# A change to a kernel

A Trainium2 kernel in raw Bass. Each change is traced through the code before it is run; then its result is given, and at the end why.

## The inputs

From the reference program:

~~~python
D_MODEL = 1024
BATCH = 1
SEQ = 256
DEPTH = 1
HEAD_DIM = 64
N_Q_HEADS = 8
N_KV_HEADS = 2
Q_PER_KV = N_Q_HEADS // N_KV_HEADS
ATTN_WIDTH = N_Q_HEADS * HEAD_DIM
KV_WIDTH = N_KV_HEADS * HEAD_DIM
WINDOW = 128
ATT_BLOCK = 128
CHUNK = 128
N_SG_GROUPS = 8
SG_GROUP_DIM = 64
SG_WIDTH = N_SG_GROUPS * SG_GROUP_DIM
SPLIT_SIZES = (ATTN_WIDTH, KV_WIDTH, KV_WIDTH, SG_WIDTH, SG_WIDTH, D_MODEL, D_MODEL)
IN_WIDTH = sum(SPLIT_SIZES)
SPLIT_POINTS = tuple(int(v) for v in np.cumsum(SPLIT_SIZES)[:-1])
N_EXPERTS = 32
TOP_K = 4
D_EXPERT = D_MODEL
SWIGLU_LIMIT = 7.0
SWIGLU_ALPHA = 1.702
MOE_BLOCK = 256
NORM_EPS = 1e-6
kernel_name = 'hybrid_gmlp_swa_sink_moe_block'
_drawn_inputs = setup_inputs
def setup_inputs(seed: int = 0) -> dict:
    key = jax.random.key(seed)
    ks = jax.random.split(key, 28)
    L, D, E, I = DEPTH, D_MODEL, N_EXPERTS, D_EXPERT
    nrm = lambda k, shape, s: jax.random.normal(k, shape, jnp.float32) * s
    gain = lambda k, shape: 1.0 + 0.05 * jax.random.normal(k, shape, jnp.float32)
    return {
        'x': nrm(ks[0], (BATCH, SEQ, D), 1.0),
        'c': nrm(ks[1], (BATCH, D), 1.0),
        'w_mod': nrm(ks[2], (L, D, 6 * D), D ** -0.5),
        'b_mod': nrm(ks[3], (L, 6 * D), 0.02),
        'g_pre_mix': gain(ks[4], (L, D)),
        'g_post_mix': gain(ks[5], (L, D)),
        'w_in': nrm(ks[6], (L, D, IN_WIDTH), D ** -0.5),
        'b_in': nrm(ks[7], (L, IN_WIDTH), 0.02),
        'attn_sinks': nrm(ks[8], (L, N_Q_HEADS), 0.5),
        'sg_ln_g': gain(ks[9], (L, SG_WIDTH)),
        'sg_ln_b': nrm(ks[10], (L, SG_WIDTH), 0.02),
        'sg_w': nrm(ks[11], (L, N_SG_GROUPS, CHUNK, CHUNK), CHUNK ** -0.5),
        'sg_b': gain(ks[12], (L, N_SG_GROUPS, CHUNK)),
        'w_br_attn': nrm(ks[13], (L, ATTN_WIDTH, D), ATTN_WIDTH ** -0.5),
        'w_br_sg': nrm(ks[14], (L, SG_WIDTH, D), SG_WIDTH ** -0.5),
        'w_out': nrm(ks[15], (L, D, D), D ** -0.5),
        'b_out': nrm(ks[16], (L, D), 0.02),
        'g_pre_ffn': gain(ks[17], (L, D)),
        'g_post_ffn': gain(ks[18], (L, D)),
        'w_router': nrm(ks[19], (L, D, E), D ** -0.5),
        'b_router': nrm(ks[20], (L, E), 0.01),
        'w_mlp1': nrm(ks[21], (L, E, D, 2 * I), D ** -0.5),
        'b_mlp1': nrm(ks[22], (L, E, 2 * I), 0.02),
        'w_mlp2': nrm(ks[23], (L, E, I, D), I ** -0.5),
        'b_mlp2': nrm(ks[24], (L, E, D), 0.02),
    }
def setup_inputs(seed=0):
    import zlib
    import numpy as np
    out = dict(_drawn_inputs(seed))
    spreads = {}
    factors = {'b_mlp1': 5.979, 'b_mlp2': 8.0}
    for name, (base, spread) in spreads.items():
        noise = np.random.default_rng([zlib.crc32(name.encode()), seed]).standard_normal(out[name].shape)
        drawn = base * np.exp(spread * noise) if base else spread * noise
        out[name] = __import__('jax').numpy.asarray(drawn.astype(out[name].dtype))
    for name, factor in factors.items():
        out[name] = (out[name] * factor).astype(out[name].dtype)
    return out
~~~

## The kernel

This version passes the check below. Parts that the changes do not touch are left out, as marked.

~~~python
from contextlib import ExitStack
import numpy as np
import concourse.bass as bass
import concourse.mybir as mybir
F32 = mybir.dt.float32
I32 = mybir.dt.int32
ACT = mybir.ActivationFunctionType
ALU = mybir.AluOpType
AX = mybir.AxisListType
P = 128
SEQ, D = 256, 1024
TT = SEQ // P
KT = D // P
# ... lines 14 to 22 stand in the diff
FRONT_SLOTS = 3
FAR = 1.0e30
MASKED = -1.0e30
# ... lines 26 to 29 left out
def layer_program(nc, t, out):
    ctx = ExitStack()
    with ctx:
        def sb(name, shape, dt=F32):
            return ctx.enter_context(nc.sbuf_tensor(name, shape, dt))
        def sem(name):
            return ctx.enter_context(nc.semaphore(name))
        W = sb("weight_slots", [P, SLOTS, KT, D])
        h2 = sb("h2", [P, TT, D])
        ident = sb("ident", [P, P])
        slot_iota = sb("slot_iota", [P, SEQ])
        b1q = sb("b1q", [P, HALF])
        posx = sb("posx", [P, TT, EXPERTS])
# ... lines 43 to 62 stand in the diff
            n = int(np.prod(dims))
            a = front[:, place[0]:place[0] + n]
            place[0] += n
            assert place[0] <= FRONT_SLOTS * PIECE, place[0]
# ... lines 67 to 72 left out
        xn = fb(TT, D)
        at = place[0] - 2 * TT * D
        pT = front[:, at:at + 24 * P].rearrange("p (i q) -> p i q", i=24)
        at = place[0]
# ... lines 77 to 79 left out
        uT = fb(4, SEQ)
        v_sg = fb(TT, SGW)
        wT = fb(GROUPS, P)
        rows = front[:, at:at + 4 * D].rearrange("p (r n) -> p r n", r=4)
        gate_sig = fb(16, SEQ)
        at = place[0]
        L1 = fb(HEADS, 2 * P)
# ... lines 87 to 94 stand in the diff
        sg_rows = front[:, at:at + GROUPS * P].rearrange("p (g s) -> p g s", g=GROUPS)
        dist = fb(2 * P)
        ln_g, ln_b, bias_vsg = fb(SGW), fb(SGW), fb(SGW)
        bias_v = fb(P)
        bias_out = fb(D)
# ... lines 100 to 111 left out
        sumsq_y, rstd_y = fcols(TT), fcols(TT)
        sumsq_x1, rstd_x1 = fcols(TT), fcols(TT)
# ... lines 114 to 124 left out
        def scols(*dims):
            n = int(np.prod(dims))
            sm[0] += n
            assert sm[0] <= 384
# ... lines 129 to 134 stand in the diff
        work = scols(TT, EXPERTS)
        top, negtop, rank, gsum = scols(TT), scols(TT), scols(TT), scols(TT)
        blocks_f = scols(EXPERTS)
        sumsq_f, rstd_f = scols(TT), scols(TT)
        banks = ctx.enter_context(nc.psum_tensor("banks", [P, 8, 512], F32))
# ... lines 140 to 150 stand in the diff
        dve_step, act_step, pool_step = sem("dve_step"), sem("act_step"), sem("pool_step")
        sq_ready, xn_ready, xnT_full = sem("sq_ready"), sem("xn_ready"), sem("xnT_full")
        cact_ready, csig_ready = sem("cact_ready"), sem("csig_ready")
# ... lines 154 to 161 stand in the diff
            "scores_full", "logits_ready", "probs_exp", "probs_ready"))
        negm_ready, sink_exp = sem("negm_ready"), sem("sink_exp")
        pT_full, pT_evac = sem("pT_full"), sem("pT_evac")
        att_full, att_evac = sem("att_full"), sem("att_evac")
        vsg_biased, vsg_gelu, vsg_ready, v_ready = map(sem, (
            "vsg_biased", "vsg_gelu", "vsg_ready", "v_ready"))
        mix_full, ysg_ready = sem("mix_full"), sem("ysg_ready")
        mod_rows_ready, rowb_full, rowb_evac = map(sem, (
            "mod_rows_ready", "rowb_full", "rowb_evac"))
        br_full, merged_ready = sem("br_full"), sem("merged_ready")
        y_full, y_biased, ysq_ready = sem("y_full"), sem("y_biased"), sem("ysq_ready")
        x1_ready, x1sq_ready, h2_ready = sem("x1_ready"), sem("x1sq_ready"), sem("h2_ready")
        h2T_full, h2T_evac = sem("h2T_full"), sem("h2T_evac")
        logits_full, lg_ready = sem("logits_full"), sem("lg_ready")
        negtop_ready, gexp_ready, chosen_ready = map(sem, (
            "negtop_ready", "gexp_ready", "chosen_ready"))
        pos_full, gates_ready, gT_full, gT_ready = map(sem, (
# ... lines 179 to 186 stand in the diff
            sem, ("gather_full", "xturn_full", "gm_full", "g_full", "l_full", "aturn_full",
                  "res_full", "combined"))
        reloaded, fsq_ready, out_ready, out_done = map(sem, (
# ... lines 190 to 201 left out
        row_back = W[:, 0, TT, :]
        y_out = W[:, 1, 0:TT, :]
        fsq_scratch = W[:, 1, TT:2 * TT, :]
        sq_scratch = gate_sig.rearrange("p g s -> p (g s)")[:, 0:TT * D].rearrange(
            "p (t n) -> p t n", t=TT)
        piece_done = [(mod_full, 1), (mod_full, 2), (z_full, 11), (z_full, 17), (z_full, 25),
                      (z_full, 31), (mod_full, 3), (mod_full, 4), (mod_full, 5), (mod_full, 6),
                      (br_full, KT), (y_full, 2 * TT)]
        block = ctx.enter_context(nc.Block())
        @block.sync
        def _(sp):
            for n in range(FRONT_PIECES):
# ... lines 214 to 219 stand in the diff
                    a = (n - IN_PIECES[0]) * D
                    b = min(a + D, IN_W)
                    sp.dma_start(W[:, s, :, 0:b - a], w_in[:, :, a:b]).then_inc(slot_full[s], 16)
                elif n in MOD_LATE:
                    a = (n - MOD_LATE[0] + 2) * D
                    sp.dma_start(W[:, s], w_mod[:, :, a:a + D]).then_inc(slot_full[s], 16)
                elif n == BR_PIECE:
                    sp.dma_start(W[:, s, 0:4], w_br_attn).then_inc(slot_full[s], 16)
                    sp.dma_start(W[:, s, 4:8], w_br_sg).then_inc(br_sg_full, 16)
                else:
                    sp.dma_start(W[:, s], w_out).then_inc(slot_full[s], 16)
            def load(e, half, used, value):
                s = 3 * half
                if used is not None:
                    sp.wait_ge(g_full, value)
                sp.dma_start(W[:, s], w1[e, :, :, 0:D]).then_inc(slot_full[s], 16)
                if used is not None:
                    sp.wait_ge(l_full, value)
                sp.dma_start(W[:, s + 1], w1[e, :, :, D:2 * D]).then_inc(slot_full[s + 1], 16)
                if used is not None:
                    sp.wait_ge(res_full, value)
                sp.dma_start(W[:, s + 2], w2[e]).then_inc(slot_full[s + 2], 16)
            sp.wait_ge(*piece_done[FRONT_PIECES - 3])
            sp.dma_start(W[:, 0], w1[0, :, :, 0:D]).then_inc(slot_full[0], 16)
            sp.wait_ge(*piece_done[FRONT_PIECES - 2])
            sp.dma_start(W[:, 1], w1[0, :, :, D:2 * D]).then_inc(slot_full[1], 16)
            sp.wait_ge(*piece_done[FRONT_PIECES - 1])
            sp.dma_start(W[:, 2], w2[0]).then_inc(slot_full[2], 16)
            sp.wait_ge(x1_ready, TT)
            sp.dma_start(park[:, 0:TT * D], x_sb.rearrange("p t n -> p (t n)")).then_inc(parked, 16)
            sp.wait_ge(rowb_evac, 4)
            sp.dma_start(park[:, TT * D:(TT + 1) * D], rows[:, 3, :]).then_inc(parked, 16)
            sp.wait_ge(parked, 32)
            sp.wait_ge(front_done, 1)
            load(1, 1, None, None)
            sp.wait_ge(table_ready, 1)
            used = sp.alloc_register("blocks_used")
            sp.reg_mov(used, 1)
            with sp.Fori(1, EXPERTS // 2) as i:
                for half in range(2):
                    n = sp.value_load(nblk[0:1, bass.ds(2 * i - 2 + half, 1)],
                                      min_val=1, max_val=MAX_BLOCKS)
# ... lines 262 to 265 left out
            sp.wait_ge(g_full, sp.snap(used))
            sp.dma_start(W[:, 0, 0:TT + 1, :].rearrange("p k n -> p (k n)"),
                         park).then_inc(reloaded, 16)
            for m in range(TT):
                sp.wait_ge(out_ready, m + 1)
                sp.dma_start(out_dram[:, m, :], y_out[:, m, :]).then_inc(out_done, 16)
            sp.wait_ge(out_done, 16 * TT)
        @block.gpsimd
        def _(pool):
            g = nc.gpsimd
            g.memset(ident[:], 0.0).then_inc(pool_step, 1)
# ... lines 277 to 290 left out
            g.iota(slot_iota[:], [[1, SEQ]], base=0, channel_multiplier=0,
                   allow_small_or_imprecise_dtypes=True).then_inc(consts_ready, 1)
            g.iota(revidx, [[-1, EXPERTS]], base=EXPERTS, channel_multiplier=0,
                   allow_small_or_imprecise_dtypes=True).then_inc(consts_ready, 1)
# ... lines 295 to 306 stand in the diff
                act.dma_start(x_sb[:, m, :], x_dram[:, m, :]).then_inc(x_in, 16)
            b_in = t["b_in"]
            vec_loads = [
                (V_C, 8, t["c"]), (V_GPREMIX, 8, t["g_pre_mix"]),
                (V_BQ, 4, b_in[:, 0:512]), (V_BK, 1, b_in[:, 512:640]),
                (V_BU, 4, b_in[:, 768:1280]), (V_BG, 16, b_in[:, 1792:3840])]
# ... lines 313 to 320 stand in the diff
                             (bias_router, t["b_router"]), (sink8, t["attn_sinks"])):
                act.dma_start(dst, src.to_broadcast([P, src.shape[1]])).then_inc(cols_in, 16)
            for half in range(2):
                act.dma_start(sg_bias[half * HD:(half + 1) * HD],
                              t["sg_b"].rearrange("l (j h) t -> (l h) j t", h=2)[half:half + 1]
                              .to_broadcast([HD, 4, P])).then_inc(cols_in, 16)
            act.dma_start(wr, t["w_router"][0].rearrange("(k p) e -> p k e", p=P)).then_inc(cols_in, 16)
# ... lines 328 to 333 stand in the diff
                             accum_out=sumsq[:, m:m + 1]).then_inc(sq_ready, 1)
            def root(n, dst):
                act.wait_ge(root_in, n + 1)
                s.activation(dst, dst, ACT.Sqrt).then_inc(root_out, 1)
            root(0, rstd)
            act.wait_ge(z_full, 1)
            s.copy(vecT[:, 0:V_ROWS], banks[:, 0, 0:V_ROWS]).then_inc(z_evac, 1)
            act.wait_ge(z_evac, 1)
            s.activation(csig, vecT[:, V_C:V_C + KT], ACT.Sigmoid).then_inc(csig_ready, 1)
# ... lines 343 to 347 left out
            act.wait_ge(modT_full, 1)
# ... lines 349 to 357 left out
            def z_tile(r, dst, width, func, bias):
                act.wait_ge(z_full, r + 1)
                src = banks[:, r % 3, 0:width]
                if bias is None:
                    s.copy(dst, src).then_inc(z_evac, 1)
                else:
                    s.activation(dst, src, func, bias=bias).then_inc(z_evac, 1)
# ... lines 365 to 379 left out
            s.copy(kT_swapped[HD:P, :], kT[0:HD, :]).then_inc(k_swapped, 1)
# ... lines 381 to 392 left out
            root(1, ln_rstd)
            for j in range(2, 16):
                gate_tile(j)
            for r in range(3):
                act.wait_ge(pT_full, r + 1)
# ... lines 398 to 406 stand in the diff
                act.wait_ge(rowb_full, i + 1)
                act.wait_ge(ysg_ready, 1)
                for j, r in enumerate(((0, 2), (1, 3))[i]):
                    s.copy(rows[:, r, :], bigf[:, j * D:(j + 1) * D]).then_inc(rowb_evac, 1)
            for m in range(TT):
# ... lines 412 to 423 stand in the diff
            s.copy(lgT, banks[0:EXPERTS, 0, 0:SEQ]).then_inc(lgT_ready, 1)
            act.wait_ge(negtop_ready, 1)
            for m in range(TT):
                last = s.activation(gates[:, m, :], lg[:, m, :], ACT.Exp, bias=negtop[:, m:m + 1])
            last.then_inc(gexp_ready, 1)
            act.wait_ge(gT_full, 1)
            s.copy(gT.rearrange("p t q -> p (t q)"),
                   banks[0:EXPERTS, 3, 0:SEQ]).then_inc(gT_ready, 1)
            for done in (xg_evac, xgT_ready, sig_ready, actT_ready):
                act.sem_inc(done, 1)
# ... lines 434 to 460 stand in the diff
                    act.reg_add(blk, blk, 1)
            total = act.snap(blk)
# ... lines 463 to 471 stand in the diff
            steps = [0]
            def link(ins):
                steps[0] += 1
                ins.then_inc(dve_step, 1)
                dve.wait_ge(dve_step, steps[0])
            roots = [0]
            def rstd_of(dst, sq, n):
                link(v.tensor_scalar(dst, sq, 1.0 / n, EPS, ALU.mult, ALU.add))
                v.reciprocal(dst, dst).then_inc(root_in, 1)
                roots[0] += 1
                dve.wait_ge(root_out, roots[0])
            dve.wait_ge(sq_ready, TT)
            rstd_of(rstd, sumsq, D)
            for m in range(TT):
                v.tensor_scalar(xn[:, m, :], x_sb[:, m, :], rstd[:, m:m + 1], None,
                                ALU.mult).then_inc(xn_ready, 1)
# ... lines 488 to 494 stand in the diff
                                   in1=vecT[:, V_GPREMIX:V_GPREMIX + KT],
                                   op0=ALU.add, op1=ALU.mult).then_inc(mod_ready, 1)
            dve.wait_ge(mod_ready, 2)
            dve.wait_ge(xnT_full, 1)
            for k in range(KT // 2):
                last = v.tensor_scalar(hT[:, k, :], bigf[:, k * SEQ:(k + 1) * SEQ], A1[:, k:k + 1],
                                       modT[:, k:k + 1], ALU.mult, ALU.add)
# ... lines 502 to 507 left out
            def logits(b, L, src, dist_b):
# ... lines 509 to 517 left out
                v.tensor_scalar(negm[:, b, :], mx[:, b, :], -0.125, None,
                                ALU.mult).then_inc(negm_ready, 1)
# ... lines 520 to 523 left out
            def probs(b, L, width):
# ... lines 525 to 528 left out
                v.tensor_tensor(L, L, den[:, b, :].unsqueeze(2).to_broadcast([P, HEADS, width]),
                                ALU.mult).then_inc(probs_ready, 1)
# ... lines 531 to 542 left out
            for m in range(TT):
                link(v.tensor_scalar(v_sg[:, m, :], v_sg[:, m, :], mv[:, m, 0:1],
                                     ln_rstd[:, m:m + 1], ALU.subtract, ALU.mult))
                link(v.tensor_tensor(v_sg[:, m, :], v_sg[:, m, :], ln_g, ALU.mult))
# ... lines 547 to 550 left out
            link(v.tensor_tensor(
                ysgT.rearrange("p j (b q) -> p j b q", b=2),
# ... lines 553 to 559 stand in the diff
            dve.sem_inc(mod_evac, 1)
            v.tensor_tensor(mod_late[lo, 0, :], mod_late[lo, 0, :], post_rows[lo, 0, :],
                            ALU.mult).then_inc(mod_rows_ready, 1)
            dve.wait_ge(mod_full, 6)
            link(v.tensor_tensor(mod_late[:, 1, :], mod_late[:, 1, :], mod_ps, ALU.add))
            v.scalar_tensor_tensor(out=mod_late[lo, 1, :], in0=mod_late[lo, 1, :], scalar=1.0,
                                   in1=post_rows[lo, 1, :], op0=ALU.add, op1=ALU.mult)
            v.tensor_tensor(mod_late[hi, 1, :], mod_late[hi, 1, :], post_rows[hi, 1, :],
                            ALU.mult).then_inc(mod_rows_ready, 1)
            for n in range(KT):
# ... lines 570 to 572 left out
                src = banks[:, n % 3, :]
                v.tensor_tensor(mT[:, n, :], src[:, 0:SEQ], gate_sig[:, n, :],
                                ALU.mult).then_inc(dve_step, 1)
                v.tensor_tensor(branch, src[:, SEQ:2 * SEQ], gate_sig[:, 8 + n, :],
                                ALU.mult).then_inc(dve_step, 1)
# ... lines 578 to 603 stand in the diff
            dve.wait_ge(logits_full, 1)
            v.tensor_tensor(lg, banks[:, 1, 0:TT * EXPERTS].rearrange("p (t e) -> p t e", t=TT),
                            bias_router.unsqueeze(1).to_broadcast([P, TT, EXPERTS]),
                            ALU.add).then_inc(lg_ready, 1)
            dve.wait_ge(lg_ready, 1)
            dve.sem_inc(front_done, 1)
            link(v.tensor_copy(work, lg))
            wide = [P, TT, EXPERTS]
            for r in range(TOP_K):
                link(v.tensor_reduce(top, work, AX.X, ALU.max))
                if r == 0:
                    v.tensor_scalar(negtop, top, -1.0, None, ALU.mult).then_inc(negtop_ready, 1)
# ... lines 616 to 629 left out
            dve.sem_inc(chosen_ready, 1)
# ... lines 631 to 634 left out
            v.tensor_tensor(gates[:], gates[:], gsum.unsqueeze(2).to_broadcast(wide),
                            ALU.mult).then_inc(gates_ready, 1)
# ... lines 637 to 641 left out
            link(v.tensor_scalar(blocks_f, pos_ps[:, 2, :], BLK + 0.5, 1.0, ALU.is_gt, ALU.add))
            for j in range(2, MAX_BLOCKS):
                link(v.scalar_tensor_tensor(out=blocks_f, in0=pos_ps[:, 2, :],
                                            scalar=BLK * j + 0.5, in1=blocks_f,
                                            op0=ALU.is_gt, op1=ALU.add))
            v.tensor_copy(nblk[:], blocks_f).then_inc(table_ready, 1)
# ... lines 648 to 676 stand in the diff
                    dve.wait_ge(act_ready, prev)
                    v.tensor_scalar(lbuf, bank_l, LIMIT, -LIMIT, ALU.min,
                                    ALU.max).then_inc(l_ready, 1)
                    dve.wait_ge(l_ready, this)
                    dve.wait_ge(g_ready, this)
                    v.scalar_tensor_tensor(out=lbuf, in0=lbuf, scalar=1.0, in1=gbuf, op0=ALU.add,
                                           op1=ALU.mult).then_inc(gl_ready, 1)
                    dve.wait_ge(gl_ready, this)
                    dve.wait_ge(sig_ready, this)
                    v.tensor_tensor(lbuf, lbuf, sig, ALU.mult).then_inc(act_ready, 1)
                    dve.reg_add(blk, blk, 1)
            dve.wait_ge(fsq_ready, TT)
# ... lines 689 to 697 stand in the diff
        def _(pe):
            mm, tr = nc.tensor.matmul, nc.tensor.transpose
# ... lines 700 to 704 left out
            tr(banks[:, 0, 0:V_ROWS], vec_rows[0:V_ROWS, :],
               ident[0:V_ROWS, 0:V_ROWS]).then_inc(z_full, 1)
# ... lines 707 to 718 left out
            def modulation(i, n):
                w = piece_in(n)
                for k in range(KT):
                    for h in range(2):
                        at = (2 * (i % 2) + h) * QUARTER
# ... lines 724 to 731 left out
            pe.wait_ge(mod_evac, 1)
            for j in range(4):
                last = tr(mod_ps[:, j * P:(j + 1) * P], mod_early[:, j * P:(j + 1) * P], ident[:])
            last.then_inc(modT_full, 1)
# ... lines 736 to 758 left out
            def scores(b, width):
# ... lines 760 to 762 left out
                for h in range(HEADS):
                    part = slice((h % 2) * HD, (h % 2 + 1) * HD)
                    keys = kT if h % 2 == h // 4 else kT_swapped
                    at = ((h % 2) * 4 + h // 2) * width
# ... lines 767 to 807 left out
            for h in range(HEADS):
                vh = slice((h // 4) * HD, (h // 4 + 1) * HD)
                rows_h = slice((h % 2) * HD, (h % 2 + 1) * HD)
                at = 1024 + (h // 2) * SEQ
# ... lines 812 to 818 left out
            for g in range(GROUPS):
                rows_g = slice((g % 2) * HD, (g % 2 + 1) * HD)
                for m in range(TT):
                    at = (g // 2) * SEQ + m * P
# ... lines 823 to 825 left out
            pe.wait_ge(mod_evac, 2)
# ... lines 827 to 830 left out
            for i in range(2):
                pe.wait_ge(mod_rows_ready, i + 1)
                if i:
                    pe.wait_ge(rowb_evac, 2)
# ... lines 835 to 851 left out
            pe.wait_ge(merged_ready, KT)
            pe.wait_ge(rowb_evac, 4)
            for m in range(TT):
# ... lines 855 to 867 stand in the diff
            pe.wait_ge(h2T_evac, 1)
            for k in range(KT):
                last = mm(banks[0:EXPERTS, 0, 0:SEQ], wr[:, k, :], hT[:, k, :], start=(k == 0),
                          stop=(k == KT - 1))
            last.then_inc(lgT_full, 1)
            pe.wait_ge(lgT_ready, 1)
# ... lines 874 to 882 left out
            mm(banks[:, 2, E:2 * E], U, chosen[:, 1, :], start=False, stop=True)
            mm(banks[:, 2, 2 * E:3 * E], ones, chosen[:, 0, :], start=True, stop=False)
            mm(banks[:, 2, 2 * E:3 * E], ones, chosen[:, 1, :], start=False,
               stop=True).then_inc(pos_full, 1)
            pe.wait_ge(gates_ready, 1)
            for m in range(TT):
# ... lines 889 to 899 stand in the diff
                pe.sem_inc(done, 1)
# ... lines 901 to 963 stand in the diff
                                      max_val=MAX_BLOCKS)
                    first = FRONT_PIECES // FRONT_SLOTS + 1 if half == 0 else 1
                    full = pe.snap(16 * i + 16 * first)
                    with pe.Fori(0, n) as _c:
                        expert_block(3 * half, full)
            total = pe.snap(blk)
            pe.wait_ge(gm_ready, total)
            pe.wait_ge(res_ready, total)
# ... lines 972 to 988 left out
~~~

## The check

Each version is built for the chip and then run in the instruction-level simulator with its race detector on. The run must end, and the outputs must be finite and agree with the reference within bounds. A version can fail by a data race, a semaphore race, a deadlock, NaN or inf, wrong values, a read of memory that it has not written, or a refusal by the build. The simulator fills memory that was never written with NaN and refuses most reads of bytes that still belong to an earlier tile.

## Change 1, to the kernel above

~~~diff
--- before.py
+++ after.py
@@ -14,9 +14,10 @@
 HEADS, KV_HEADS, HD = 8, 2, 64
 GROUPS, SGW = 8, 512
 EXPERTS, TOP_K = 32, 4
-BLK = 64
+BLK = 32
 MAX_BLOCKS = SEQ // BLK
 HALF = 512
+NQ, QW = 4, D // 4
 QUARTER = 32
 ALPHA, LIMIT, EPS = 1.702, 7.0, 1e-6
 SLOTS, PIECE = 6, KT * D
@@ -43,20 +44,20 @@
         gates = sb("gates", [P, TT, EXPERTS])
         nblk = sb("nblk", [P, EXPERTS], I32)
         sel = sb("sel", [P, TT, BLK])
-        gsel = sb("gsel", [P, TT, 2, BLK])
+        gsel = sb("gsel", [P, TT, NQ, BLK])
         bsel = sb("bsel", [P, 4, BLK])
-        work_sb = sb("work_sb", [P, 7, HALF])
+        work_sb = sb("work_sb", [P, 7, QW])
         xg_rows, xgT, gbuf, sig, lbuf, actT, y_sb = (work_sb[:, i, :] for i in range(7))
         gm = sb("gm", [P, TT, P])
+        mod_late = sb("mod_late", [P, 2, HALF])
+        post_rows = sb("post_rows", [P, 2, HALF])
         small = sb("small", [P, 384])
         work_flat = work_sb[:].rearrange("p a b -> p (a b)")
         U, ones = work_flat[:, 0:P], work_flat[:, P:2 * P]
-        revidx = work_flat[:, 2 * P:2 * P + EXPERTS]
-        gT = work_flat[0:EXPERTS, 512:512 + SEQ].rearrange("p (t q) -> p t q", t=TT)
-        wr = work_flat[:, 768:1024].rearrange("p (k e) -> p k e", k=KT)
-        b2_sb = work_flat[0:EXPERTS, 1024:2048]
-        mod_late = work_flat[:, 2048:3072].rearrange("p (i n) -> p i n", i=2)
-        lgT = work_flat[0:EXPERTS, 3072:3072 + SEQ]
+        gT = work_flat[0:EXPERTS, 256:512].rearrange("p (t q) -> p t q", t=TT)
+        lgT = work_flat[0:EXPERTS, 256:512]
+        wr = work_flat[:, 512:768].rearrange("p (k e) -> p k e", k=KT)
+        b2_sb = work_flat[0:EXPERTS, 768:1792]
         front = W[:, FRONT_SLOTS:SLOTS, :, :].rearrange("p s k n -> p (s k n)")
         place = [0]
         def fb(*dims):
@@ -87,8 +88,6 @@
         L0 = fb(HEADS, P)
         mT = front[:, at:at + KT * SEQ].rearrange("p (k s) -> p k s", k=KT)
         mod_early = front[:, at:at + HALF]
-        post_rows = front[:, place[0] - HEADS * P:place[0]].rearrange(
-            "p (i n) -> p i n", i=2)
         at = place[0]
         yattT = fb(4, SEQ)
         ysgT = fb(4, SEQ)
@@ -129,6 +128,7 @@
             a = small[:, sm[0] - n:sm[0]]
             return a if len(dims) == 1 else a.rearrange("p (a b) -> p a b", a=dims[0])
         bias_router = scols(EXPERTS)
+        revidx = scols(EXPERTS)
         lg = scols(TT, EXPERTS)
         picked = scols(TT, EXPERTS)
         chosen = scols(TT, EXPERTS)
@@ -140,11 +140,14 @@
         big = banks[:, 4:8, :]
         bigf = big.rearrange("p b n -> p (b n)")
         mod_ps = banks[:, 3, :]
-        bank_g, bank_l, bank_y, bank_x = (banks[:, b, :] for b in range(4))
-        sums = bigf.rearrange("p (t n) -> p t n", t=TT)
+        bank_g, bank_l, bank_y, bank_x = (banks[:, b, 0:QW] for b in range(4))
+        turned_g = bank_g
+        y_ps = bigf.rearrange("p (t n) -> p t n", t=TT)
+        sums = big.rearrange("p q (t n) -> p q t n", t=TT)
         park = nc.dram_tensor("parked", (P, (TT + 1) * D), F32).ap()
         slot_full = [sem(f"slot_full_{s}") for s in range(SLOTS)]
         br_sg_full = sem("br_sg_full")
+        early_issued, rest_issued = sem("early_issued"), sem("rest_issued")
         x_in, vecs_in, bmod_in, sgw_in, cols_in = map(sem, (
             "x_in", "vecs_in", "bmod_in", "sgw_in", "cols_in"))
         consts_ready, masked_w = sem("consts_ready"), sem("masked_w")
@@ -154,8 +157,8 @@
         k_swapped = sem("k_swapped")
         root_in, root_out = sem("root_in"), sem("root_out")
         mod_full, mod_ready = sem("mod_full"), sem("mod_ready")
-        mod_evac, modT_full, post_in, lgT_full, lgT_ready = map(sem, (
-            "mod_evac", "modT_full", "post_in", "lgT_full", "lgT_ready"))
+        mod_evac, modT_full, late_in, lgT_full, lgT_ready = map(sem, (
+            "mod_evac", "modT_full", "late_in", "lgT_full", "lgT_ready"))
         hT_dve, hT_act = sem("hT_dve"), sem("hT_act")
         z_full, z_evac = sem("z_full"), sem("z_evac")
         scores_full, logits_ready, probs_exp, probs_ready = map(sem, (
@@ -179,8 +182,9 @@
             "pos_full", "gates_ready", "gT_full", "gT_ready"))
         b2_used = sem("b2_used")
         table_ready, front_done, parked = sem("table_ready"), sem("front_done"), sem("parked")
-        sel_ready, gsel_ready, g_ready, l_ready, gl_ready, act_ready = map(sem, (
-            "sel_ready", "gsel_ready", "g_ready", "l_ready", "gl_ready", "act_ready"))
+        sel_ready, gsel_ready, bsel_ready, pool_waits, g_ready, l_ready, gl_ready, act_ready = map(
+            sem, ("sel_ready", "gsel_ready", "bsel_ready", "pool_waits", "g_ready", "l_ready",
+                  "gl_ready", "act_ready"))
         xg_evac, xgT_ready, gm_ready, sig_ready, actT_ready, res_ready = map(sem, (
             "xg_evac", "xgT_ready", "gm_ready", "sig_ready", "actT_ready", "res_ready"))
         gather_full, xturn_full, gm_full, g_full, l_full, aturn_full, res_full, combined = map(
@@ -214,6 +218,10 @@
                 s = n % FRONT_SLOTS
                 if n >= FRONT_SLOTS:
                     sp.wait_ge(*piece_done[n - FRONT_SLOTS])
+                if n == 1:
+                    sp.wait_ge(early_issued, 1)
+                if n == 2:
+                    sp.wait_ge(rest_issued, 1)
                 if n in MOD_EARLY:
                     sp.dma_start(W[:, s], w_mod[:, :, n * D:(n + 1) * D]).then_inc(slot_full[s], 16)
                 elif n in IN_PIECES:
@@ -295,12 +303,46 @@
             pool.wait_ge(z_evac, 3)
             g.affine_select(out=wT, in_=wT, compare_op=ALU.is_ge, fill=0.0, base=0,
                             pattern=[[0, GROUPS], [1, P]], channel_multiplier=-1).then_inc(masked_w, 1)
+            for done in (sel_ready, gsel_ready, bsel_ready):
+                pool.sem_inc(done, 1)
+            pool.wait_ge(table_ready, 1)
+            pool.wait_ge(gates_ready, 1)
+            blk = pool.alloc_register("pool_block")
+            pool.reg_mov(blk, 1)
+            with pool.Fori(0, EXPERTS) as e:
+                n = pool.value_load(nblk[0:1, bass.ds(e, 1)], min_val=1, max_val=MAX_BLOCKS)
+                with pool.Fori(0, n) as c:
+                    prev = pool.snap(blk)
+                    pool.wait_ge(gather_full, prev)
+                    pool.wait_ge(gm_full, prev)
+                    pool.sem_inc(pool_waits, 1)
+                    for m in range(TT):
+                        last = g.tensor_tensor(
+                            sel[:, m, :], slot_iota[:, bass.ds(c * BLK, BLK)],
+                            posx[:, m, bass.ds(e, 1)].to_broadcast([P, BLK]), ALU.is_equal)
+                    last.then_inc(sel_ready, 1)
+                    pool.wait_ge(sel_ready, pool.snap(prev + 1))
+                    pool.sem_inc(pool_waits, 1)
+                    for m in range(TT):
+                        last = g.tensor_tensor(
+                            gsel[:, m], sel[:, m:m + 1, :].to_broadcast([P, NQ, BLK]),
+                            gates[:, m, bass.ds(e, 1)].unsqueeze(2).to_broadcast([P, NQ, BLK]),
+                            ALU.mult)
+                    last.then_inc(gsel_ready, 1)
+                    pool.wait_ge(l_full, prev)
+                    pool.sem_inc(pool_waits, 1)
+                    g.tensor_copy(bsel[:], ident[:, bass.ds(4 * e, 4)].unsqueeze(2)
+                                  .to_broadcast([P, 4, BLK])).then_inc(bsel_ready, 1)
+                    pool.reg_add(blk, blk, 1)
+            pool.wait_ge(gather_full, pool.snap(blk))
+            pool.sem_inc(pool_waits, 1)
+            g.memset(sel[:], 0.0).then_inc(sel_ready, 1)
         @block.scalar
         def _(act):
             s = nc.scalar
-            def spread_rows(eng, dst, src, done):
+            def spread_rows(dst, src, done):
                 for r in range(src.shape[0] // HALF):
-                    eng.dma_start(dst[r * QUARTER:(r + 1) * QUARTER, :],
+                    act.dma_start(dst[r * QUARTER:(r + 1) * QUARTER, :],
                                   src[r * HALF:(r + 1) * HALF].unsqueeze(0).to_broadcast(
                                       [QUARTER, HALF])).then_inc(done, 16)
             for m in range(TT):
@@ -313,8 +355,9 @@
             for r, n, v in vec_loads:
                 act.dma_start(vec_rows[r:r + n, :], v.rearrange("a (r c) -> (a r) c", c=P)
                               ).then_inc(vecs_in, 16)
-            for i, dst in enumerate((mod_early, mod_late[:, 0, :], mod_late[:, 1, :])):
-                spread_rows(act, dst, t["b_mod"][0, i * 4 * HALF:(i + 1) * 4 * HALF], bmod_in)
+            b_mod, row4 = t["b_mod"][0], 4 * HALF
+            spread_rows(mod_early, b_mod[0:row4], bmod_in)
+            act.sem_inc(early_issued, 1)
             act.dma_start(sg_rows, t["sg_w"].rearrange("l g t s -> t (l g) s")).then_inc(sgw_in, 16)
             for dst, src in ((bias_v, b_in[:, 640:768]), (bias_vsg, b_in[:, 1280:1792]),
                              (ln_g, t["sg_ln_g"]), (ln_b, t["sg_ln_b"]), (bias_out, t["b_out"]),
@@ -328,6 +371,12 @@
             act.dma_start(b2_sb, t["b_mlp2"][0]).then_inc(cols_in, 16)
             act.dma_start(b1q[:], t["b_mlp1"].rearrange("l e (n c) -> (l e n) c", c=HALF)
                           ).then_inc(cols_in, 16)
+            spread_rows(mod_late[:, 0, :], b_mod[row4:2 * row4], late_in)
+            spread_rows(mod_late[:, 1, :], b_mod[2 * row4:3 * row4], late_in)
+            spread_rows(post_rows[:, 0, :], t["g_post_mix"][0], late_in)
+            spread_rows(post_rows[0:2 * QUARTER, 1, :], t["g_pre_ffn"][0], late_in)
+            spread_rows(post_rows[2 * QUARTER:P, 1, :], t["g_post_ffn"][0], late_in)
+            act.sem_inc(rest_issued, 1)
             for m in range(TT):
                 act.wait_ge(x_in, 16 * TT)
                 s.activation(xn[:, m, :], x_sb[:, m, :], ACT.Square,
@@ -398,9 +447,6 @@
                 b = 2 * (r % 2)
                 s.copy(pT[:, 8 * r:8 * r + 8, :].rearrange("p i q -> p (i q)"),
                        bigf[:, b * 512:(b + 2) * 512]).then_inc(pT_evac, 1)
-            spread_rows(act, post_rows[:, 0, :], t["g_post_mix"][0], post_in)
-            spread_rows(act, post_rows[0:2 * QUARTER, 1, :], t["g_pre_ffn"][0], post_in)
-            spread_rows(act, post_rows[2 * QUARTER:P, 1, :], t["g_post_ffn"][0], post_in)
             act.wait_ge(att_full, 1)
             s.copy(yattT.rearrange("p j s -> p (j s)"), bigf[:, 1024:2048]).then_inc(att_evac, 1)
             for i in range(2):
@@ -412,12 +458,11 @@
                 act.wait_ge(y_biased, 2 * m + 2)
                 s.activation(sq_scratch[:, m, :], xn[:, m, :], ACT.Square,
                              accum_out=sumsq_y[:, m:m + 1]).then_inc(ysq_ready, 1)
-            root(2, rstd_y)
-            for m in range(TT):
+                root(2 + 2 * m, rstd_y[:, m:m + 1])
                 act.wait_ge(x1_ready, m + 1)
                 s.activation(sq_scratch[:, m, :], x_sb[:, m, :], ACT.Square,
                              accum_out=sumsq_x1[:, m:m + 1]).then_inc(x1sq_ready, 1)
-            root(3, rstd_x1)
+                root(3 + 2 * m, rstd_x1[:, m:m + 1])
             act.wait_ge(h2T_full, 1)
             s.copy(hT.rearrange("p k s -> p (k s)"), bigf).then_inc(h2T_evac, 1)
             act.wait_ge(lgT_full, 1)
@@ -434,27 +479,29 @@
             act.wait_ge(table_ready, 1)
             blk = act.alloc_register("act_block")
             act.reg_mov(blk, 1)
+            def gathered(count, read):
+                act.wait_ge(gather_full, count)
+                act.wait_ge(xturn_full, read)
+                s.copy(xg_rows, bank_x).then_inc(xg_evac, 1)
+                act.wait_ge(xturn_full, count)
+                act.wait_ge(l_full, read)
+                s.copy(xgT, bank_y).then_inc(xgT_ready, 1)
+            gathered(2, 1)
             with act.Fori(0, EXPERTS) as e:
                 n = act.value_load(nblk[0:1, bass.ds(e, 1)], min_val=1, max_val=MAX_BLOCKS)
                 with act.Fori(0, n) as _c:
                     prev = act.snap(blk)
                     this = act.snap(prev + 1)
-                    act.wait_ge(gather_full, this)
-                    act.wait_ge(xturn_full, prev)
-                    s.copy(xg_rows, bank_x).then_inc(xg_evac, 1)
-                    act.wait_ge(xturn_full, this)
-                    act.wait_ge(l_full, prev)
-                    s.copy(xgT, bank_y).then_inc(xgT_ready, 1)
-                    act.wait_ge(gm_full, this)
-                    act.wait_ge(combined, this)
-                    s.copy(gm[:].rearrange("p t q -> p (t q)"),
-                           bank_x[:, 0:SEQ]).then_inc(gm_ready, 1)
                     act.wait_ge(g_ready, this)
                     act.wait_ge(act_ready, prev)
                     s.activation(sig, gbuf, ACT.Sigmoid, scale=ALPHA).then_inc(sig_ready, 1)
+                    gathered(act.snap(prev + 2), this)
+                    act.wait_ge(gm_full, this)
+                    act.wait_ge(combined, this)
+                    s.copy(gm[:].rearrange("p t q -> p (t q)"), turned_g).then_inc(gm_ready, 1)
                     act.wait_ge(aturn_full, this)
                     act.wait_ge(res_full, prev)
-                    s.copy(actT, bank_x).then_inc(actT_ready, 1)
+                    s.copy(actT, bank_l).then_inc(actT_ready, 1)
                     act.wait_ge(res_full, this)
                     act.wait_ge(combined, this)
                     s.copy(y_sb, bank_y).then_inc(res_ready, 1)
@@ -463,9 +510,10 @@
             act.wait_ge(combined, total + 1)
             act.wait_ge(reloaded, 16)
             for m in range(TT):
-                s.activation(fsq_scratch[:, m, :], sums[:, m, :], ACT.Square,
+                s.activation(fsq_scratch[:, m, :].rearrange("p (q n) -> p q n", q=NQ),
+                             sums[:, :, m, :], ACT.Square,
                              accum_out=sumsq_f[:, m:m + 1]).then_inc(fsq_ready, 1)
-            root(4, rstd_f)
+            root(6, rstd_f)
         @block.vector
         def _(dve):
             v = nc.vector
@@ -488,7 +536,7 @@
             dve.wait_ge(csig_ready, 1)
             v.tensor_tensor(cact, vecT[:, V_C:V_C + KT], csig, ALU.mult).then_inc(cact_ready, 1)
             dve.wait_ge(mod_full, 2)
-            dve.wait_ge(bmod_in, 16 * 12)
+            dve.wait_ge(bmod_in, 16 * 4)
             v.tensor_tensor(mod_early, mod_early, mod_ps, ALU.add).then_inc(mod_evac, 1)
             dve.wait_ge(mod_ready, 1)
             v.scalar_tensor_tensor(out=A1, in0=modT[:, 8:16], scalar=1.0,
@@ -553,7 +601,7 @@
                 bigf[:, 0:1024].rearrange("p (j b q) -> p j b q", j=4, b=2),
                 sg_bias.unsqueeze(2).to_broadcast([P, 4, 2, P]), ALU.add))
             v.tensor_tensor(ysgT, ysgT, uT, ALU.mult).then_inc(ysg_ready, 1)
-            dve.wait_ge(post_in, 16 * 6)
+            dve.wait_ge(late_in, 16 * 14)
             lo, hi = slice(0, P // 2), slice(P // 2, P)
             dve.wait_ge(mod_full, 4)
             link(v.tensor_tensor(mod_late[:, 0, :], mod_late[:, 0, :], mod_ps, ALU.add))
@@ -578,26 +626,25 @@
                 steps[0] += 2
                 dve.wait_ge(dve_step, steps[0])
                 v.tensor_tensor(mT[:, n, :], mT[:, n, :], branch, ALU.add).then_inc(merged_ready, 1)
-            for m in range(TT):
+            dve.wait_ge(rowb_evac, 4)
+            for m in range(TT):
+                one = slice(m, m + 1)
                 for h in range(2):
                     dve.wait_ge(y_full, 2 * m + h + 1)
                     c = slice(h * 512, (h + 1) * 512)
-                    v.tensor_tensor(xn[:, m, c], sums[:, m, c], bias_out[:, c],
+                    v.tensor_tensor(xn[:, m, c], y_ps[:, m, c], bias_out[:, c],
                                     ALU.add).then_inc(y_biased, 1)
-            dve.wait_ge(ysq_ready, TT)
-            rstd_of(rstd_y, sumsq_y, D)
-            dve.wait_ge(rowb_evac, 4)
-            for m in range(TT):
+                dve.wait_ge(ysq_ready, m + 1)
+                rstd_of(rstd_y[:, one], sumsq_y[:, one], D)
                 link(v.scalar_tensor_tensor(out=xn[:, m, :], in0=xn[:, m, :],
-                                            scalar=rstd_y[:, m:m + 1], in1=rows[:, 0, :],
+                                            scalar=rstd_y[:, one], in1=rows[:, 0, :],
                                             op0=ALU.mult, op1=ALU.mult))
                 v.tensor_tensor(x_sb[:, m, :], x_sb[:, m, :], xn[:, m, :],
                                 ALU.add).then_inc(x1_ready, 1)
-            dve.wait_ge(x1sq_ready, TT)
-            rstd_of(rstd_x1, sumsq_x1, D)
-            for m in range(TT):
+                dve.wait_ge(x1sq_ready, m + 1)
+                rstd_of(rstd_x1[:, one], sumsq_x1[:, one], D)
                 link(v.scalar_tensor_tensor(out=h2[:, m, :], in0=x_sb[:, m, :],
-                                            scalar=rstd_x1[:, m:m + 1], in1=rows[:, 1, :],
+                                            scalar=rstd_x1[:, one], in1=rows[:, 1, :],
                                             op0=ALU.mult, op1=ALU.mult))
                 v.tensor_tensor(h2[:, m, :], h2[:, m, :], rows[:, 2, :],
                                 ALU.add).then_inc(h2_ready, 1)
@@ -648,29 +695,16 @@
             dve.wait_ge(b2_used, 1)
             v.memset(y_sb, 0.0).then_inc(res_ready, 1)
             v.memset(gm[:], 0.0).then_inc(gm_ready, 1)
-            for done in (sel_ready, gsel_ready, g_ready, l_ready, gl_ready, act_ready):
+            for done in (g_ready, l_ready, gl_ready, act_ready):
                 dve.sem_inc(done, 1)
             dve.wait_ge(table_ready, 1)
-            dve.wait_ge(gates_ready, 1)
             blk = dve.alloc_register("dve_block")
             dve.reg_mov(blk, 1)
             with dve.Fori(0, EXPERTS) as e:
                 n = dve.value_load(nblk[0:1, bass.ds(e, 1)], min_val=1, max_val=MAX_BLOCKS)
-                with dve.Fori(0, n) as c:
+                with dve.Fori(0, n) as _c:
                     prev = dve.snap(blk)
                     this = dve.snap(prev + 1)
-                    dve.wait_ge(gm_full, prev)
-                    dve.wait_ge(l_full, prev)
-                    for m in range(TT):
-                        last = v.tensor_scalar(sel[:, m, :], slot_iota[:, bass.ds(c * BLK, BLK)],
-                                               posx[:, m, bass.ds(e, 1)], None, ALU.is_equal)
-                    last.then_inc(sel_ready, 1)
-                    dve.wait_ge(sel_ready, this)
-                    for m in range(TT):
-                        v.tensor_scalar(gsel[:, m], sel[:, m:m + 1, :].to_broadcast([P, 2, BLK]),
-                                        gates[:, m, bass.ds(e, 1)], None, ALU.mult)
-                    v.tensor_copy(bsel[:], ident[:, bass.ds(4 * e, 4)].unsqueeze(2)
-                                  .to_broadcast([P, 4, BLK])).then_inc(gsel_ready, 1)
                     dve.wait_ge(g_full, this)
                     v.tensor_scalar(gbuf, bank_g, LIMIT, None, ALU.min).then_inc(g_ready, 1)
                     dve.wait_ge(l_full, this)
@@ -689,9 +723,10 @@
             rstd_of(rstd_f, sumsq_f, D)
             dve.wait_ge(reloaded, 16)
             for m in range(TT):
-                link(v.scalar_tensor_tensor(out=y_out[:, m, :], in0=sums[:, m, :],
-                                            scalar=rstd_f[:, m:m + 1], in1=row_back,
-                                            op0=ALU.mult, op1=ALU.mult))
+                link(v.scalar_tensor_tensor(
+                    out=y_out[:, m, :].rearrange("p (q n) -> p q n", q=NQ), in0=sums[:, :, m, :],
+                    scalar=rstd_f[:, m:m + 1], in1=row_back.rearrange("p (q n) -> p q n", q=NQ),
+                    op0=ALU.mult, op1=ALU.mult))
                 v.tensor_tensor(y_out[:, m, :], y_out[:, m, :], x1_back[:, m, :],
                                 ALU.add).then_inc(out_ready, 1)
         @block.tensor
@@ -855,13 +890,14 @@
                 for h in range(2):
                     c = slice(h * 512, (h + 1) * 512)
                     for k in range(KT):
-                        last = mm(sums[:, m, c], mT[:, k, m * P:(m + 1) * P], w[:, k, c],
+                        last = mm(y_ps[:, m, c], mT[:, k, m * P:(m + 1) * P], w[:, k, c],
                                   start=(k == 0), stop=(k == KT - 1))
                     last.then_inc(y_full, 1)
-            pe.wait_ge(y_biased, 4)
-            pe.wait_ge(h2_ready, TT)
-            for k in range(KT):
-                for m in range(TT):
+            for m in range(TT):
+                if m == 0:
+                    pe.wait_ge(y_biased, 2 * TT)
+                pe.wait_ge(h2_ready, m + 1)
+                for k in range(KT):
                     last = tr(bigf[:, k * SEQ + m * P:k * SEQ + (m + 1) * P],
                               h2[:, m, k * P:(k + 1) * P], ident[:])
             last.then_inc(h2T_full, 1)
@@ -889,11 +925,10 @@
                 last = tr(banks[0:E, 3, m * P:(m + 1) * P], gates[:, m, :], ident[:])
             last.then_inc(gT_full, 1)
             pe.wait_ge(gT_ready, 1)
-            for m in range(TT):
-                for h in range(2):
-                    c = slice(h * 512, (h + 1) * 512)
-                    last = mm(sums[:, m, c], gT[:, m, :], b2_sb[:, c], start=True, stop=False,
-                              skip_group_check=True)
+            for q in range(NQ):
+                for m in range(TT):
+                    last = mm(sums[:, q, m, :], gT[:, m, :], b2_sb[:, q * QW:(q + 1) * QW],
+                              start=(m == 0), stop=False, skip_group_check=True)
             last.then_inc(b2_used, 1)
             for done in (xturn_full, gm_full, g_full, l_full, aturn_full, res_full, combined,
                          gather_full):
@@ -901,63 +936,70 @@
             pe.wait_ge(table_ready, 1)
             blk = pe.alloc_register("pe_block")
             pe.reg_mov(blk, 1)
-            part = [slice(0, BLK), slice(BLK, 2 * BLK)]
-            cols = [slice(0, HALF), slice(HALF, D)]
+            part = [slice(q * BLK, (q + 1) * BLK) for q in range(NQ)]
+            cols = [slice(q * QW, (q + 1) * QW) for q in range(NQ)]
+            def gather():
+                for m in range(TT):
+                    for q in range(NQ):
+                        last = mm(bank_x[part[q], :], sel[:, m, :], h2[:, m, cols[q]],
+                                  start=(m == 0), stop=(m == TT - 1))
+                last.then_inc(gather_full, 1)
             def combine(stop):
                 for m in range(TT):
-                    for h in range(2):
-                        last = mm(sums[:, m, cols[h]], gm[part[h], m, :], y_sb[part[h], :],
+                    for q in range(NQ):
+                        last = mm(sums[:, q, m, :], gm[part[q], m, :], y_sb[part[q], :],
                                   start=False, stop=stop, skip_group_check=True)
                 last.then_inc(combined, 1)
             def turn(bank, rows_sb, full):
-                for j in range(4):
+                for j in range(2):
                     last = tr(bank[:, j * P:(j + 1) * P], rows_sb[:, j * P:(j + 1) * P], ident[:])
                 last.then_inc(full, 1)
             def layer(bank, w, turned, bias_row, full):
                 if bias_row is not None:
-                    for h in range(2):
-                        mm(bank[part[h], :], bsel[:, bias_row + h, :], b1q[:], start=True,
-                           stop=False)
+                    for q in range(NQ):
+                        mm(bank[part[q], :], bsel[:, bias_row + q // 2, :],
+                           b1q[:, (q % 2) * QW:(q % 2 + 1) * QW], start=True, stop=False)
                 for k in range(KT):
-                    at = (k % 4) * P + (k // 4) * BLK
-                    for h in range(2):
-                        last = mm(bank[part[h], :], turned[:, at:at + BLK], w[:, k, cols[h]],
+                    at = (k % 2) * P + (k // 2) * BLK
+                    for q in range(NQ):
+                        last = mm(bank[part[q], :], turned[:, at:at + BLK], w[:, k, cols[q]],
                                   start=(bias_row is None and k == 0), stop=(k == KT - 1))
                 last.then_inc(full, 1)
             def expert_block(base, full):
                 prev = pe.snap(blk)
                 this = pe.snap(prev + 1)
-                pe.wait_ge(sel_ready, this)
-                pe.wait_ge(actT_ready, prev)
-                for m in range(TT):
-                    for h in range(2):
-                        last = mm(bank_x[part[h], :], sel[:, m, :], h2[:, m, cols[h]],
-                                  start=(m == 0), stop=(m == TT - 1))
-                last.then_inc(gather_full, 1)
+                following = pe.snap(prev + 2)
                 pe.wait_ge(gm_ready, prev)
-                pe.wait_ge(res_ready, prev)
-                combine(False)
-                pe.wait_ge(xg_evac, this)
-                turn(bank_y, xg_rows, xturn_full)
-                pe.wait_ge(gsel_ready, this)
-                for m in range(TT):
-                    last = tr(bank_x[:, m * P:(m + 1) * P],
-                              gsel[:, m].rearrange("p a s -> p (a s)"), ident[:])
-                last.then_inc(gm_full, 1)
-                pe.wait_ge(g_ready, prev)
+                pe.wait_ge(bsel_ready, this)
                 pe.wait_ge(xgT_ready, this)
                 pe.wait_ge(slot_full[base], full)
                 layer(bank_g, W[:, base], xgT, 0, g_full)
-                pe.wait_ge(l_ready, prev)
+                pe.wait_ge(sel_ready, following)
+                gather()
+                pe.wait_ge(actT_ready, prev)
                 pe.wait_ge(slot_full[base + 1], full)
                 layer(bank_l, W[:, base + 1], xgT, 2, l_full)
-                pe.wait_ge(gm_ready, this)
+                pe.wait_ge(res_ready, prev)
+                combine(False)
+                pe.wait_ge(xg_evac, following)
+                turn(bank_y, xg_rows, xturn_full)
+                pe.wait_ge(g_ready, this)
+                pe.wait_ge(gsel_ready, this)
+                for m in range(TT):
+                    last = tr(turned_g[:, m * P:(m + 1) * P],
+                              gsel[:, m].rearrange("p a s -> p (a s)"), ident[:])
+                last.then_inc(gm_full, 1)
                 pe.wait_ge(act_ready, this)
-                turn(bank_x, lbuf, aturn_full)
+                turn(bank_l, lbuf, aturn_full)
                 pe.wait_ge(actT_ready, this)
+                pe.wait_ge(xgT_ready, following)
                 pe.wait_ge(slot_full[base + 2], full)
                 layer(bank_y, W[:, base + 2], actT, None, res_full)
                 pe.reg_add(blk, blk, 1)
+            pe.wait_ge(sel_ready, 2)
+            gather()
+            pe.wait_ge(xg_evac, 2)
+            turn(bank_y, xg_rows, xturn_full)
             with pe.Fori(0, EXPERTS // 2) as i:
                 for half in range(2):
                     n = pe.value_load(nblk[0:1, bass.ds(2 * i + half, 1)], min_val=1,
~~~

### Trace

1. The hunks in order.
 - Constants: BLK 64→32, so MAX_BLOCKS is 8. New NQ=4, QW=256.
 - SBUF: gsel becomes [P,2,4,32] and work_sb [P,7,256]. mod_late and post_rows get tensors of their own. gT, lgT, wr and b2_sb move within work_flat. revidx moves to small.
 - PSUM: bank_g, bank_l, bank_y and bank_x take 256 columns of banks 0-3. turned_g is bank 0. sums is viewed as [q, t, n] over banks 4-7, with y_ps as the old view.
 - Semaphores: early_issued, rest_issued, late_in, bsel_ready, pool_waits.
 - SP: two waits, before pieces 1 and 2.
 - Pool: a new loop builds sel, gsel and bsel.
 - ACT: bias and post loads come early, roots are per m, and the expert loop gathers one block ahead.
 - DVE: the sel/gsel/bsel work is removed, and the norm is done per m.
 - PE: h2 turns are per m, b2 seeding is by bank, and the expert loop is pipelined with a prologue gather.

2. Does SBUF still fit? Per partition in bytes:
 - W 196608, h2 8192, ident 512, slot_iota 1024, b1q 2048, posx 256, gates 256, nblk 128.
 - sel 256, gsel 1024, bsel 512, work_sb 7168, gm 1024, mod_late 4096, post_rows 4096, small 1536.
 - The sum is 228736 against 229376 (224 KiB). The same listing for the old code gives 228480. That already exceeds the roughly 208 KiB left after the descriptor carve-out in the Trainium skill's SBUF page, and that version builds. Growth is 256 bytes and 640 remain, so this closes, on the printed tensors.

3. Do the carved columns fit?
 - work_flat has 1792 columns, and b2_sb ends at 1792.
 - In small, the printed columns are 32+32+64+64+64+64+8+32+4 = 364, within 384.
 - lgT and gT share 256:512. ACT writes gT only after gT_full, which PE signals after its logits turns, so lgT has been read by then.
 - y_sb overlaps the end of b2_sb. `dve.wait_ge(b2_used, 1)` stands before its memset. Closed.

4. Do the early loads stall the front? ACT issues the mod_early rows, then `act.sem_inc(early_issued, 1)`, with no printed wait before it. The rest follow up to rest_issued. SP piece 0 waits for neither. The destinations mod_late and post_rows are now private. The late count is 4+4+4+2+2 = 16 rows of 512 if every source had 2048 values. The post gains have 1024 each, so the DMAs number 4+4+2+2+2 = 14, which agrees with `dve.wait_ge(late_in, 16 * 14)`. Closed.

5. Does the per-m norm deadlock? The roots on ACT are 2,3,4,5, then `root(6, rstd_f)`. DVE calls rstd_of in the same order: y0, x1_0, y1, x1_1. For m=0, DVE's x1_ready 1 comes before its wait for x1sq_ready 1. DVE waits `rowb_evac, 4` earlier than before, but ACT makes those copies before its y loop and PE needs nothing from this DVE loop for them. PE transposes h2 into bigf only after `y_biased, 2 * TT`, so y_ps is no longer read. Closed.

6. Are the accumulation flags sound? The b2 seeding uses `start=(m == 0)` for bank 4+q. By the Trainium skill's PSUM page the first clears the bank's bits, and the m=1 write, to disjoint columns without the flag, overwrites clear bits. In combine, row tile q writes only bank 4+q, so no two row tiles share a bank. In gather and layer, part[q] begins at 0, 32, 64 and 96, so each start clears only its own quadrant. Closed.

7. Pool's operands are all SBUF: sel, gsel, bsel, slot_iota, posx, ident, gates. nblk, and the work before it on DVE, is covered by table_ready, and gates by gates_ready. The lines writing posx are left out. Pool can legally touch all of these memories. The Trainium skill does not list which comparisons Pool's tensor_tensor accepts.

8. Counts at the start of the expert loops: PE does `pe.sem_inc(done, 1)` for xturn_full, gm_full, g_full, l_full, aturn_full, res_full, combined and gather_full, so each is 1. Pool sets sel_ready, gsel_ready and bsel_ready to 1. gm_ready and res_ready are 1 from the DVE memsets.

9. Pool, first trip, prev=1: `pool.wait_ge(gather_full, prev)` and `pool.wait_ge(gm_full, prev)` pass at 1. The sel write brings sel_ready to 2. gsel follows and gsel_ready is 2. `pool.wait_ge(l_full, prev)` passes at 1, and bsel_ready is 2.

10. PE prologue: `pe.wait_ge(sel_ready, 2)` passes, and gather() makes gather_full 2. ACT's `gathered(2, 1)` copies bank_x, so xg_evac is 2. The turn makes xturn_full 2, and ACT then copies xgT, so xgT_ready is 2. The prologue holds no gm turn, so gm_full stays 1.

11. PE, first block, prev=1, this=2, following=3: gm_ready 1, bsel_ready 2, xgT_ready 2 and the slot wait pass. layer(bank_g) makes g_full 2. Next is `pe.wait_ge(sel_ready, following)`, that is sel_ready ≥ 3. Can Pool supply it?

12. Pool, second trip, prev=2. Each expert runs at least one block (`min_val=1`) and there are 32 experts, so this trip always exists. gather_full ≥ 2 holds from the prologue. Then `pool.wait_ge(gm_full, prev)` wants gm_full ≥ 2. sel is written only after it, so sel_ready stays 2.

13. Who raises gm_full to 2? Only `last.then_inc(gm_full, 1)` in expert_block, after the turned_g transposes. In PE's program that stands below `pe.wait_ge(sel_ready, following)`, gather(), layer l, combine and the bank_y turn. PE's queue is in order at a wait; only weight loads are pulled ahead, by the Trainium skill's TensorE page. So PE waits for sel_ready 3 from Pool, and Pool waits for gm_full 2 from PE.

14. Could another increment break the cycle? The trailing `g.memset(sel[:], 0.0).then_inc(sel_ready, 1)` is after Pool's loop. The one sem_inc of gm_full is already counted. DVE no longer increments sel_ready. In the old loop PE waited for sel_ready `this` and turned gm in the same block, so the same gm_full wait on DVE was satisfiable. Moving the gather one block ahead has removed that slack, while Pool still waits for gm_full before sel. The cycle is closed.

15. The other engines add no way out. ACT, after sig of block 1, waits gather_full 3. DVE waits l_full 2. Both come from PE behind the same wait. SP waits for block completions.

16. Weighing: the space, column, root and accumulation questions closed. Whether Pool accepts the comparison is the only build doubt. The cycle in steps 11 to 13 holds on every schedule, in PE's first expert block and Pool's second trip, before any output is written. The forecast is a hang.

Verdict before the run: it deadlocks (chance of passing: 3 in 100).

### Result

The version was refused by the build.

~~~text
AssertionError: tensor_tensor on nc.gpsimd: is_equal with in0 dt.float32, in1 dt.float32 and out dt.float32 has no Pool-engine datapath: with a floating-point out the Pool engine runs only pow, or add, subtract and mult on floating-point inputs (neuron-cc: NCC_IBIR766 "the Pool engine only supports pow/add/subtract/mult for float TensorTensor", or NCC_IXCG966 / NCC_IXCG083 when in0 is a 32- or 64-bit integer); use nc.vector.tensor_tensor
  line 1028, in kernel: layer_program(nc, t, out)
  line 281, in layer_program: @block.gpsimd
  line 320, in _: last = g.tensor_tensor(
~~~

## Trying a fix

The message refuses `last = g.tensor_tensor(` at line 320: Pool has no float `tensor_tensor` datapath for `is_equal`; with a float output that form runs only pow, add, subtract and mult. The change moved the `sel` comparison from DVE's `tensor_scalar` to this form. The repair keeps it on Pool, in the old `tensor_scalar` form, because PE wants the next block's `sel` before DVE reaches that block. The neighbouring `gsel` product is a permitted mult. Steps 11 to 13 found a second fault behind the refusal: Pool's second `sel` waits for `gm_full` 2, which PE raises only after `sel_ready` 3. `gm_full` protects `gsel`, so its wait moves there. `sel` waits for `gather_full` and, in its place, `gsel_ready` for Pool's own earlier reads; the closing memset gets the same wait.

~~~diff
--- before.py
+++ after.py
@@ -315,12 +315,13 @@
                     prev = pool.snap(blk)
                     pool.wait_ge(gather_full, prev)
-                    pool.wait_ge(gm_full, prev)
+                    pool.wait_ge(gsel_ready, prev)
                     pool.sem_inc(pool_waits, 1)
                     for m in range(TT):
-                        last = g.tensor_tensor(
+                        last = g.tensor_scalar(
                             sel[:, m, :], slot_iota[:, bass.ds(c * BLK, BLK)],
-                            posx[:, m, bass.ds(e, 1)].to_broadcast([P, BLK]), ALU.is_equal)
+                            posx[:, m, bass.ds(e, 1)], None, ALU.is_equal)
                     last.then_inc(sel_ready, 1)
                     pool.wait_ge(sel_ready, pool.snap(prev + 1))
+                    pool.wait_ge(gm_full, prev)
                     pool.sem_inc(pool_waits, 1)
                     for m in range(TT):
@@ -336,4 +337,5 @@
                     pool.reg_add(blk, blk, 1)
             pool.wait_ge(gather_full, pool.snap(blk))
+            pool.wait_ge(gsel_ready, pool.snap(blk))
             pool.sem_inc(pool_waits, 1)
             g.memset(sel[:], 0.0).then_inc(sel_ready, 1)
~~~

Pool's second trip now writes `sel` at `gather_full` 2 and `gsel_ready` 2, so PE gets `sel_ready` 3, proceeds to `gm_full` 2, and only then does Pool replace `gsel`. After the last trip both closing counts equal `blk`, and the memset supplies the final lookahead. No storage is added. The main risk is that Pool also refuses `is_equal` in `tensor_scalar`; left-out lines or an unseen race in the new pipeline come next. A pass is somewhat more likely than not. Chance of passing: 62 in 100.

The patched version passed the check.

The run confirms that the build takes `is_equal` in `g.tensor_scalar` and that the whole patch passes the check; the patched version was not run on a chip. It cures both faults and keeps the comparison on Pool and the gather one block ahead. The `gsel_ready` waits were not tested alone. For the cycle, PE could instead turn `gsel` before waiting for the next `sel`, giving up the overlap of that gather with DVE's read of `bank_g`.

## Why change 1 failed

The rule is the message's own: it goes by instruction form, operation and dtype, and `sel`, `slot_iota` and `posx` all take the `dt=F32` default of `sb`. The assertion stops the build at the call, before any program exists. Before the change the comparison was `v.tensor_scalar` on DVE, with `posx` as a per-partition scalar.

For the second fault, not run by itself, the rule is that a wait may not depend on an increment which stands, in another engine's program order, behind a wait for what this engine produces only after its own wait. Formerly DVE, which then built the mask, and PE worked on the same block's mask.

On a chip. The build refuses this version, so no program exists and nothing reaches a chip.

The trace in hindsight. Step 7 stops short. It says that Pool "can legally touch all of these memories" and leaves open which comparisons tensor_tensor accepts. Step 16 calls that "the only build doubt" and still ranks the hang first, though a refusal by the build comes before any run. The printed code showed fp32 operands under `ALU.is_equal` and the move from `v.tensor_scalar` to `g.tensor_tensor`.

The cycle of steps 11 to 13 holds on recounting, and the patched version does not have it. No run showed the hang itself, because the build refused the version that contains it.

Step 4 has a false aside: five sources of 2048 values would give 20 rows of 512, not 16. Its count of 14 DMAs is right.

To carry over. When an elementwise instruction is put on Pool, check its form and operation against what Pool accepts for the operand dtypes: an fp32 `is_equal` in tensor_tensor is refused. Settle an open legality doubt before forecasting a hang, because the build comes first.
